# A change to a kernel

A Trainium2 kernel in raw Bass. Each change is traced through the code before it is run; then its result is given, and at the end why.

## The inputs

From the reference program:

~~~python
D_MODEL = 1024
BATCH = 1
SEQ = 512
DEPTH = 2
N_MIXERS = 2
SB_HEADS = 16
SB_HEAD_DIM = D_MODEL // SB_HEADS
Q_BLOCK = 128
HG_EXPAND = 128
HG_HEADS = D_MODEL // HG_EXPAND
HG_KEY_DIM = HG_EXPAND
HG_VAL_DIM = D_MODEL // HG_HEADS
HG_CHUNK = 64
D_FF = 4 * D_MODEL
N_SB = (DEPTH + N_MIXERS - 1) // N_MIXERS
N_HG = DEPTH // N_MIXERS
EPS = 1e-6
CHUNK = 64
CONV_K = 4
GLA_HEADS = 4
GLA_DK = 64
GLA_DV = 128
GLA_QK = GLA_HEADS * GLA_DK
GLA_WIDTH = GLA_HEADS * GLA_DV
GLA_GATE_RANK = 16
GLA_GATE_TEMP = 16.0
DIFF_HEADS = 4
DIFF_DH = 64
DIFF_DV = 2 * DIFF_DH
DIFF_QK = DIFF_HEADS * 2 * DIFF_DH
DIFF_WIDTH = DIFF_HEADS * DIFF_DV
MIX_WIDTH = GLA_WIDTH + DIFF_WIDTH
GLA_CONV_WIDTH = 2 * GLA_QK + GLA_WIDTH
SPLIT_SIZES = (GLA_QK, GLA_QK, GLA_WIDTH, GLA_GATE_RANK, GLA_WIDTH,
               DIFF_QK, DIFF_QK, DIFF_WIDTH, DIFF_WIDTH)
IN_WIDTH = 2 * GLA_QK + 2 * GLA_WIDTH + GLA_GATE_RANK + 2 * DIFF_QK + 2 * DIFF_WIDTH
_drawn_inputs = setup_inputs
def setup_inputs(seed=0):
    out = dict(first_inputs(seed))
    for name, value in second_inputs(seed + 1).items():
        if name != "x":
            out[name + "_2"] = value
    return out
def setup_inputs(seed=0):
    import zlib
    import numpy as np
    out = dict(_drawn_inputs(seed))
    spreads = {}
    factors = {'norm_gains': 2.988,
     'sb_q_gain': 8.0,
     'sb_k_gain': 8.0,
     'hg_norm_gain': 8.0,
     'b_ada_2': 3.701,
     'norm_g_2': 8.0,
     'w_gk_2': 3.286,
     'b_gk_2': 8.0,
     'gla_norm_g_2': 8.0,
     'qn_g_2': 8.0,
     'kn_g_2': 8.0,
     'lam_q1_2': 8.0,
     'lam_k1_2': 8.0,
     'lam_q2_2': 6.952,
     'lam_k2_2': 8.0,
     'diff_norm_g_2': 8.0}
    for name, (base, spread) in spreads.items():
        noise = np.random.default_rng([zlib.crc32(name.encode()), seed]).standard_normal(out[name].shape)
        drawn = base * np.exp(spread * noise) if base else spread * noise
        out[name] = __import__('jax').numpy.asarray(drawn.astype(out[name].dtype))
    for name, factor in factors.items():
        out[name] = (out[name] * factor).astype(out[name].dtype)
    return out
~~~

## The kernel

This version passes the check below. Parts that the changes do not touch are left out, as marked.

~~~python
import math
from contextlib import ExitStack
import numpy as np
import concourse.bass as bass
from concourse import mybir
P = 128
SEQ = 512
D_MODEL = 1024
KT = D_MODEL // P
ST = SEQ // P
D_FF = 4 * D_MODEL
FH = D_FF // 2 // P
EPS = 1e-6
LAM_INIT = [0.8 - 0.6 * math.exp(-0.3 * l) for l in range(2)]
NEG = -1e30
FAR = 1e30
DH = 64
PAIRS = D_MODEL // P
HG_HEADS = D_MODEL // P
CHUNK = 64
NCH = SEQ // CHUNK
DIFF_HEADS = 4
GLA_PAIRS = 2
GATE_RANK = 16
MOD_TILES = 3 * KT
F32 = mybir.dt.float32
F32R = mybir.dt.float32r
I32 = mybir.dt.int32
ALU = mybir.AluOpType
# ... lines 30 to 35 stand in the diff
T_HG = T_MLP0 + 2 * (FH + 2 * KT)
T_HG_O = T_HG + 4 * HG_HEADS
T_MLP1 = T_HG_O + KT
T_B2 = T_MLP1 + 2 * (FH + 2 * KT)
B2_TILES = 1 + 6 * GLA_PAIRS + 4 * DIFF_HEADS + KT
T_END = T_B2 + 2 * B2_TILES
RAW = 4
ADA = 3
UPDATES = 8 * KT
GLA_Q, GLA_K, GLA_V, GLA_R, GLA_Z, DIFF_Q, DIFF_K, DIFF_V, DIFF_Z = 0, 256, 512, 1024, 1040, 1552, 2064, 2576, 3088
B2_COLUMNS = [GLA_R]
for _p in range(GLA_PAIRS):
    B2_COLUMNS += [GLA_Q + P * _p, GLA_K + P * _p, GLA_V + 2 * P * _p, GLA_V + 2 * P * _p + P, GLA_Z + 2 * P * _p,
                   GLA_Z + 2 * P * _p + P]
for _h in range(DIFF_HEADS):
    B2_COLUMNS += [m + P * _h for m in (DIFF_Q, DIFF_K, DIFF_V, DIFF_Z)]
M_ONES, M_HEADS, M_ID, M_KEEP = range(4)
N_MATS = M_KEEP + ST
# ... lines 54 to 83 left out
def build_program(nc, stream, ada_w, x_in, vecs_in, mats_in, lvmask_in, wgk_in, y_out):
    with ExitStack() as ctx:
# ... lines 86 to 100 left out
        mats = sb("mats", [P, N_MATS, P], F32)
# ... lines 102 to 108 left out
        with nc.sbuf_tensor("a_hi1", [P, KT, SEQ], F32R) as a_hi1, nc.sbuf_tensor("a_lo1", [P, KT, SEQ], F32R) as a_lo1:
            pass
        scr2 = sb("scr2", [P, 16, SEQ], F32)
# ... lines 112 to 116 left out
        ps_zt = ctx.enter_context(nc.psum_tensor("ps_zt", [P, 4, SEQ], F32))
        ps_z, ps_t = [ps_zt[:, i] for i in range(3)], ps_zt[:, 3]
# ... lines 119 to 125 left out
        tile_used = sem("tile_used")
# ... lines 127 to 146 left out
        def vec(name, k=0):
            return vecs[:, VC[name] + k:VC[name] + k + 1]
# ... lines 149 to 158 left out
        def split_hi(act, t):
            act.wait_ge(raw_in[raw_slot(t)], raw_count(t))
            if t.rep >= 2:
                act.wait_ge(tile_used, t.of(1, -1))
# ... lines 163 to 171 left out
        def split_lo_dve(dve, t):
            dve.wait_ge(whi_ready, t.of(1, 1))
            dve.wait_ge(wlo_ready, t.v)
            nc.vector.tensor_tensor(w_lo[:, t.rep % 2], raw[:, raw_slot(t)], w_hi[:, t.rep % 2].bitcast(F32),
                                    ALU.subtract).then_inc(wlo_ready, 1)
        def gemm(pe, t, o, rhs, kts, first, last, waits=None, free=None):
# ... lines 178 to 193 left out
            if kts[-1][1] == KT - 1:
                ins.then_inc(tile_used, 1)
# ... lines 196 to 203 left out
        def early_hi(act, n, k, gain):
            act.activation(h_hi[:, k], x[:, k], ACT.Copy, scale=gain(k)).then_inc(hhi_ready, 1)
        def early_lo(dve, n, k, gain):
            dve.wait_ge(hhi_ready, KT * n + k + 1)
            nc.vector.scalar_tensor_tensor(h_lo[:, k], x[:, k], gain(k), h_hi[:, k].bitcast(F32), ALU.mult,
                                           ALU.subtract).then_inc(h_ready, 1)
        def rstd_act(act, n, power=-0.5):
            act.wait_ge(nstat_ready, n + 1)
            act.activation(rstd_x, ps_s[:], ACT.Ln, bias=small[:, 0:1], scale=1.0 / D_MODEL).then_inc(nln_done, 1)
            act.wait_ge(nln_done, n + 1)
            act.activation(rstd_x, rstd_x, ACT.Exp, scale=power).then_inc(nrstd_ready, 1)
# ... lines 215 to 220 left out
        def norm_pe(pe, n):
# ... lines 222 to 225 left out
            nc.tensor.matmul(ps_s[:], mats[:, M_ONES], acc[:], start=True, stop=True).then_inc(nstat_ready, 1)
        def norm_act(act, n, shift):
            rstd_act(act, n)
            for k in range(KT):
                act.wait_ge(h_tmp, KT * (n - 4) + k + 1)
                act.activation(h_hi[:, k], tmp_x[k % 2], ACT.Identity, bias=shift(k)).then_inc(hhi_ready, 1)
        def norm_dve(dve, n, gain, shift, tiles_before):
            dve.wait_ge(nrstd_ready, n + 1)
            nc.vector.memset(acc[:], 0.0).then_inc(acc_zero, 1)
            dve.wait_ge(tile_used, tiles_before)
            for k in range(KT):
# ... lines 237 to 239 left out
                nc.vector.scalar_tensor_tensor(tmp_x[k % 2], x[:, k], gain(k), rstd_x, ALU.mult,
                                               ALU.mult).then_inc(h_tmp, 1)
# ... lines 242 to 244 left out
        def lo_part(dve, n, k, shift):
            dve.wait_ge(hhi_ready, KT * n + k + 1)
            hi = h_hi[:, k].bitcast(F32)
            nc.vector.scalar_tensor_tensor(h_lo[:, k], tmp_x[k % 2], shift(k), hi, ALU.add,
                                           ALU.subtract).then_inc(h_ready, 1)
# ... lines 250 to 252 left out
        def resid_dve(dve, t, d, r, q, gate=None, squares=True, down=False, nxt=None):
            dve.wait_ge(tile_used, t.of(1, 1))
            xd, bank = x[:, d.v], ps_g[(d if down else t).rep % 2][:]
            if down:
                dve.wait_ge(x_ready, r.v)
                nc.vector.tensor_tensor(tmp_x[0], bank, rstd_x, ALU.mult).then_inc(scaled, 1)
# ... lines 259 to 262 left out
            else:
                nc.vector.scalar_tensor_tensor(xd, bank, gate(d), xd, ALU.mult, ALU.add).then_inc(x_ready, 1)
# ... lines 265 to 279 left out
        def prologue_act(act):
            c3 = small[:, 16:24]
            act.wait_ge(matr_ready, 3)
            act.activation(c3, c3, ACT.Exp, scale=-1.0).then_inc(csil_act, 1)
            act.wait_ge(csil_act, 1)
            act.activation(c3, c3, ACT.Ln, bias=1.0).then_inc(csil_act, 1)
            act.wait_ge(csil_dve, 1)
            act.activation(c3, small[:, 24:32], ACT.Exp).then_inc(csil_act, 1)
        def blocks(ap, n):
            return ap.rearrange("p (b n) -> p b n", n=n)
        class Unit:
# ... lines 291 to 294 left out
            def act_square(self, act, n, src):
                if n.rep:
                    act.wait_ge(self.stat_ready, n.v)
                act.activation(self.sq, src, ACT.Square).then_inc(self.sq_ready, 1)
# ... lines 299 to 304 left out
            def act_rstd(self, act, n, used, k):
# ... lines 306 to 308 left out
                act.activation(self.rstd, ps_s[:], ACT.Ln, bias=small[:, 0:1],
                               scale=1.0 / self.width).then_inc(self.ln_done, 1)
                act.wait_ge(self.ln_done, n.of(1, 1))
                act.activation(self.rstd, self.rstd, ACT.Exp, scale=-0.5).then_inc(self.rstd_ready, 1)
        class Turn:
            def __init__(self, name, bank):
                self.bank = bank
                self.src_ready, self.turned, self.done = (sem(name + "_src_ready"), sem(name + "_turned"),
                                                          sem(name + "_done"))
            def pe(self, pe, n, src, ready=None, free=None):
                pe.wait_ge(*(ready or (self.src_ready, n.of(1, 1))))
                if n.rep:
                    pe.wait_ge(self.done, n.v)
# ... lines 322 to 327 left out
            def dve(self, dve, n, dst):
                dve.wait_ge(self.turned, n.of(1, 1))
                nc.vector.tensor_copy(dst, self.bank[:]).then_inc(self.done, 1)
        class LogSig:
            def __init__(self, name, buf):
                self.buf = buf
                self.abs_ready, self.exp_done = sem(name + "_abs_ready"), sem(name + "_exp_done")
                self.ln_ready, self.ready = sem(name + "_ln_ready"), sem(name + "_ready")
            def dve_abs(self, dve, n, src):
                if n.rep:
                    dve.wait_ge(self.ready, n.v)
                absolute(self.buf, src).then_inc(self.abs_ready, 1)
            def act(self, act, n):
                act.wait_ge(self.abs_ready, n.of(1, 1))
                act.activation(self.buf, self.buf, ACT.Exp, scale=-1.0).then_inc(self.exp_done, 1)
                act.wait_ge(self.exp_done, n.of(1, 1))
                act.activation(self.buf, self.buf, ACT.Ln, bias=1.0).then_inc(self.ln_ready, 1)
            def dve_min(self, dve, n, src, dst):
                dve.wait_ge(self.ln_ready, n.of(1, 1))
                return nc.vector.scalar_tensor_tensor(dst, src, 0.0, self.buf, ALU.min,
                                                      ALU.subtract).then_inc(self.ready, 1)
# ... lines 349 to 358 left out
        qk_ready, z_ready, abs_ready, e_done, l_ready = (ev("qk_ready"), ev("z_ready"), ev("abs_ready"),
# ... lines 360 to 384 left out
        def att_pv(pe, b):
            pe.wait_ge(wt_second, b.of(ST, ST))
            pe.wait_ge(wt_first, b.of(ST, ST))
            pe.wait_ge(att_turn.done, b.of(1, 1))
# ... lines 389 to 432 left out
        def att_abs_act(act, a, j):
# ... lines 434 to 437 left out
            act.activation(e_b[j][:, :, 0:w], z_bank[Z_SIDE[j]][:, :, 0:w], ACT.Abs).then_inc(abs_ready, 1)
        def att_log_act(act, a, j):
            e = e_b[j][:, :, 0:P * (j + 1)]
            act.wait_ge(abs_ready, unit(a, j, 1))
# ... lines 442 to 569 left out
        def out_act(act, T, R, Q, squares=True, last=False, nxt=None):
# ... lines 571 to 576 left out
        def out_pool(pool, T, last=False):
            for d in range(KT - 2 if last else KT - 1):
                split_lo(pool, At(T + d + 2))
        def out_dve(dve, T, R, Q, gate=None, squares=True, nxt=None, low=False):
# ... lines 581 to 641 left out
        def ffn_act(act, m, T, n, R, Q, nxt=None):
# ... lines 643 to 645 left out
            for half in range(2):
                for quarter in (2 * half, 2 * half + 1):
                    dst = a_hi0 if quarter % 2 == 0 else a_hi1
                    for j in quarter_loop(act, m, quarter):
                        for k in range(4):
# ... lines 651 to 660 left out
                            act.wait_ge(tile_used, t.of(1, 1))
# ... lines 662 to 665 left out
                            act.activation(dst[:, At(k, j, 4).v], r_b[k % 2], ACT.Square).then_inc(ahi_ready, 1)
# ... lines 667 to 689 left out
        def ffn_dve(dve, m, T, n, R, Q, nxt=None):
# ... lines 691 to 693 left out
            for half in range(2):
                for quarter in (2 * half, 2 * half + 1):
                    hi, lo = (a_hi0, a_lo0) if quarter % 2 == 0 else (a_hi1, a_lo1)
                    for j in quarter_loop(dve, m, quarter):
                        for k in range(4):
# ... lines 699 to 704 left out
                            nc.vector.tensor_tensor(s_b[k % 2], r_b[k % 2], r_b[k % 2],
                                                    ALU.mult).then_inc(asq_ready, 1)
                            dve.wait_ge(asq_ready, u.of(1, 1))
                            dve.wait_ge(ahi_ready, u.of(1, 1))
                            nc.vector.tensor_tensor(lo[:, at], s_b[k % 2], hi[:, at].bitcast(F32),
                                                    ALU.subtract).then_inc(a_ready, 1)
# ... lines 711 to 719 left out
            nc.vector.scalar_tensor_tensor(mod[:, m, KT:2 * KT], mod[:, m, KT:2 * KT], 1.0, g, ALU.add,
                                           ALU.mult).then_inc(mod_ready, 1)
# ... lines 722 to 740 left out
        ORDER_HG = [NL - 1] + list(range(NL - 1))
# ... lines 742 to 783 left out
        def hg_pv_pe(pe, a):
            pe.wait_ge(hsel_done, a.of(8, 8))
            pe.wait_ge(hsi_ready, a.of(2, 2))
            pe.wait_ge(h_turn.done, a.of(1, 1))
# ... lines 788 to 829 left out
        def hg_e_act(act, a, l):
            if l == 7:
# ... lines 832 to 834 left out
                act.activation(kl_b[:, 0:SEQ - P], d_b[1][:, 0:SEQ - P], ACT.Exp, scale=-1.0).then_inc(hkp_ready, 1)
                act.activation(eb_b, bb[a.rep % 2], ACT.Exp).then_inc(heb_ready, 1)
# ... lines 837 to 841 left out
            act.activation(blocks(e2_b[l % 2], n), d[:, :, n:2 * n], ACT.Exp).then_inc(he_ready, 1)
            act.wait_ge(hdk_ready, exp_n(a, l))
            act.wait_ge(hlev_ready, a.of(NL, l if l >= 2 else 0))
            act.activation(blocks(kp_b[l % 2], 2 * n)[:, :, 0:n], d[:, :, 0:n], ACT.Exp,
                           scale=-1.0).then_inc(hkp_ready, 1)
        def hg_front_act(act, g, part):
            act.wait_ge(hu_ready, g.of(4, part + 1))
            if g.rep or part:
                act.wait_ge(h_ls.ready, g.of(3, max(part - 1, 0)))
            act.activation(ls_b, u_b[part % 2], ACT.Abs).then_inc(h_ls.abs_ready, 1)
            h_ls.act(act, g.map(3, max(part - 1, 0)))
        def hg_last_act(act, g, part):
            par = g.rep % 2
            if part == 0:
# ... lines 856 to 858 left out
                act.activation(kk[par], kf_b, ACT.Exp).then_inc(hk_ready, 1)
            else:
                dst, done = (qq[par], hqe_ready) if part == 2 else (sg[par], hsg_ready)
                act.wait_ge(h_ls.ready, g.of(3, part))
                act.activation(dst, dst, ACT.Exp).then_inc(done, 1)
        def hg_act(act, g, a, b):
# ... lines 865 to 893 left out
            if a:
                act.wait_ge(hinter_ready, a.of(2, 1))
                act.wait_ge(hpv_ready, a.v)
                act.activation(si_b[:, 0:SEQ], ps_z[2][:], ACT.Copy).then_inc(hsi_ready, 1)
                act.wait_ge(hinter_ready, a.of(2, 2))
                act.activation(si_b[:, SEQ:SEQ + 2 * P], ps_z[0][:, 0:2 * P], ACT.Copy).then_inc(hsi_ready, 1)
        def hg_front_dve(dve, g, part, stage=0):
# ... lines 901 to 903 left out
            if stage == 0:
                dve.wait_ge(tile_used, t.of(1, part + 1))
# ... lines 906 to 911 left out
                elif g.rep:
                    if part == 0:
                        dve.wait_ge(hq_ready, g.v)
                    else:
                        dve.wait_ge(h_ls.ready, g.of(3))
                nc.vector.tensor_tensor(bank, ps_g[part % 2][:], rstd_x, ALU.mult).then_inc(hu_ready, 1)
# ... lines 918 to 923 left out
            if part == 0:
# ... lines 925 to 928 left out
                dve.wait_ge(h_ls.ready, n.of(1, 1))
                nc.vector.tensor_tensor(kf_b, lf_b, bank, ALU.subtract).then_inc(hkf_ready, 1)
# ... lines 931 to 939 left out
                nc.vector.tensor_tensor(cc[par], bb[par], kf_b, ALU.subtract).then_inc(hc_ready, 1)
# ... lines 941 to 947 left out
        def hg_q_dve(dve, g):
            q = qq[g.rep % 2]
            dve.wait_ge(hqe_ready, g.of(1, 1))
            nc.vector.tensor_tensor(q, q, u_b[0], ALU.mult).then_inc(hq_ready, 1)
        def hg_qk_dve(dve, a, l):
            par = a.rep % 2
            if l == 7:
                dve.wait_ge(heb_ready, a.of(1, 1))
                dve.wait_ge(hinter_ready, a.of(2))
                nc.vector.tensor_tensor(qr_b[:, P:SEQ], qq[par][:, P:SEQ], eb_b[:, P:SEQ],
                                        ALU.mult).then_inc(hqr_ready, 1)
                dve.wait_ge(hkp_ready, exp_n(a, 7))
                nc.vector.tensor_scalar(kv_b[:, 0:P], kl_b[:, 0:P], eb_b[:, 2 * P - 1:2 * P], None,
                                        ALU.mult).then_inc(hqr_ready, 1)
                nc.vector.tensor_scalar(kv_b[:, P:2 * P], kl_b[:, P:2 * P], eb_b[:, 3 * P - 1:3 * P], None,
                                        ALU.mult).then_inc(hqr_ready, 1)
                dve.wait_ge(hqr_ready, a.of(4, 2))
                nc.vector.tensor_scalar(kv_b[:, 2 * P:3 * P], kv_b[:, 0:P], eb_b[:, 3 * P - 1:3 * P], None,
                                        ALU.mult).then_inc(hqr_ready, 1)
# ... lines 967 to 972 left out
            nc.vector.tensor_tensor(blocks(qp_b[l % 2], 2 * n)[:, :, n:2 * n], blocks(qq[par], 2 * n)[:, :, n:2 * n],
                                    blocks(e2_b[l % 2], n), ALU.mult).then_inc(hqk_ready, 1)
        def hg_sel_dve(dve, a, n):
# ... lines 976 to 981 left out
            dst, src, mask = blocks(sd_b, P), blocks(ps_z[n % 3][:], P), lvmask[:, ORDER_HG[n]]
            shape = [P, ST, P]
            if n:
                w = LEVELS[ORDER_HG[n]]
                dst, src = (v.rearrange("p i (b n) -> p i b n", n=2 * w)[:, :, :, w:2 * w] for v in (dst, src))
                mask, shape = blocks(mask, 2 * w)[:, :, w:2 * w], [P, ST, P // (2 * w), w]
            nc.vector.copy_predicated(dst, mask.unsqueeze(1).to_broadcast(shape), src).then_inc(hsel_done, 1)
        def hg_dve(dve, g, a, b):
# ... lines 990 to 1003 left out
            if b:
                dve.wait_ge(h_unit.rstd_ready, b.of(1, 1))
                dve.wait_ge(holo_ready, b.v)
                nc.vector.scalar_tensor_tensor(ot_b, ps_o[:], vec("hgg"), hrstd_b, ALU.mult,
                                               ALU.mult).then_inc(hot_ready, 1)
                dve.wait_ge(hot_ready, b.of(1, 1))
                dve.wait_ge(hsg_ready, b.of(1, 1))
                nc.vector.tensor_tensor(ot_b, ot_b, sg[b.rep % 2], ALU.mult).then_inc(hog_ready, 1)
# ... lines 1012 to 1014 left out
            if b:
                dve.wait_ge(hohi_ready, b.of(1, 1))
                nc.vector.tensor_tensor(a_lo0[:, b.v], ot_b, a_hi0[:, b.v].bitcast(F32),
                                        ALU.subtract).then_inc(holo_ready, 1)
# ... lines 1019 to 1038 left out
        def hg_d_pool(pool, a, l):
# ... lines 1040 to 1042 left out
            if l == 7:
                n = SEQ // P - 1
                nc.gpsimd.tensor_tensor(blocks(d[:, 0:n * P], P), blocks(c[:, 0:n * P], P),
                                        b[:, P - 1:n * P:P].unsqueeze(2).to_broadcast([P, n, P]),
                                        ALU.subtract).then_inc(hdk_ready, 1)
                return
            w = LEVELS[l]
            b, c, d = blocks(b, 2 * w), blocks(c, 2 * w), blocks(d, 2 * w)
            ref = b[:, :, w - 1:w].to_broadcast([P, SEQ // (2 * w), w])
            nc.gpsimd.tensor_tensor(d[:, :, w:2 * w], b[:, :, w:2 * w], ref, ALU.subtract).then_inc(hd_ready, 1)
            nc.gpsimd.tensor_tensor(d[:, :, 0:w], c[:, :, 0:w], ref, ALU.subtract).then_inc(hdk_ready, 1)
        def hg_pool(pool, g, a, b):
            for l in EXP_HG:
                if a: hg_d_pool(pool, a, l)
        ITEMS = [("gla", p) for p in range(GLA_PAIRS)] + [("diff", h) for h in range(DIFF_HEADS)]
        FIRST_TILE = {it: 1 + 6 * it[1] if it[0] == "gla" else 1 + 6 * GLA_PAIRS + 4 * it[1] for it in ITEMS}
        OWN = {"gla": {}, "diff": {1: [("evac", 0)], 2: [("stat", "q")], 3: [("evac", 1)], 4: [("stat", "k")],
# ... lines 1060 to 1079 stand in the diff
                                  10: [("olo", 1)]},
                ("diff", "diff"): {0: [("scores", 0)], 1: [("scores", 1)], 2: [("attn", 0), ("scores", 2)],
                                   4: [("attn", 1), ("scores", 3)], 5: [("attn", 2)], 7: [("attn", 3)],
                                   8: [("pv",), ("square", "o")], 9: [("stat", "o")], 10: [("olo", "o")]}}
        LAST, D2, D3 = ITEMS[-1], ITEMS[-2], ITEMS[-1]
        DRAIN = [step for group in (
            (("out", 0, 0, 2),), (("pv", D2), ("square", "o", D2)), (("scores", 1, D3),), (("soft", 0, D3),),
            (("out", 0, 2, 4),), (("attn", 0, D3),), (("ln", 3, D3), ("stat", "o", D2), ("scores", 2, D3)),
            (("evac2", 3, D3), ("exp", 3, D3), ("soft", 1, D3)), (("out", 0, 4, 6),),
            (("attn", 1, D3), ("evac3", 3, D3), ("scores", 3, D3)), (("olo", "o", D2), ("soft", 2, D3)),
            (("out", 1, 0, 3),), (("attn", 2, D3), ("soft", 3, D3)), (("out", 1, 3, 6),), (("attn", 3, D3),),
            (("out", 0, 6, 7),), (("pv", D3), ("square", "o", D3)), (("out", 1, 6, 7),),
            (("stat", "o", D3), ("olo", "o", D3))
        ) for step in group]
        def schedule():
            steps = [("gemm", 0, 0), ("gemm", 0, 1), ("gate_in",)]
            left = {}
            before = None
            for it in ITEMS + [None]:
                n = 0 if it is None else (12 if it[0] == "gla" else 8)
                due = [list(left.get(i, [])) for i in range(16)]
# ... lines 1101 to 1109 stand in the diff
                        for s in back[i]:
                            due[i].append(s + (before,))
                            if s[0] == "scores":
                                due[i].append(("soft", s[1], before))
                if it == LAST:
                    due[6].append(("scores", 0, it))
                for half in range(n):
                    steps.append(("gemm", FIRST_TILE[it] + half // 2, half % 2))
                    steps += due[half]
                left = {i - n: due[i] for i in range(n, 16) if due[i]}
                if it is None:
                    steps += [("split",)] + DRAIN
                before = it
            return steps
# ... lines 1124 to 1130 stand in the diff
        def swish_n(c, it, l):
            return l * len(SWISH) + SWISH.index((c, it)) + 1
        def item_n(it, l, per=1):
            return (l * (GLA_PAIRS if it[0] == "gla" else DIFF_HEADS) + it[1]) * per
        def parity(it):
            return ITEMS.index(it) % 2
# ... lines 1137 to 1142 stand in the diff
        at_b = scr2[:, 6:10]
        def s_bank(it, j, m):
            return ps_zt[:, 2 * (j % 2) + m] if it == LAST else ps_z[m]
        def t_bank(it, j):
            return ps_zt[:, 2 * (j % 2)] if it == LAST else ps_z[2]
        p_b = [[scr2[:, 10 + 2 * j + m] for m in range(2)] for j in range(2)]
        b_ls, b_turn = LogSig("b_ls", bls_b), Turn("b_turn", ps_t)
        b_unit = Unit("b_unit", M_HEADS, DH, bsq_b, brstd_b)
        cv_first = ev("cv_first")
        bstd_used, bexp_ready, bres_ready, cv_done, dv_ready = (ev("bstd_used"), ev("bexp_ready"), ev("bres_ready"),
                                                                ev("cv_done"), ev("dv_ready"))
        glr_ready, gate_ready, gx_ready, gb_ready = ev("glr_ready"), ev("gate_ready"), ev("gx_ready"), ev("gb_ready")
        gdec_ready, gdec_exp, gdec_end, gk_ready = ev("gdec_ready"), ev("gdec_exp"), ev("gdec_end"), ev("gk_ready")
# ... lines 1156 to 1162 left out
        N_BACK = 2 * GLA_PAIRS + DIFF_HEADS
        def out_n(it, m, l):
            return l * N_BACK + (2 * it[1] + m if it[0] == "gla" else 2 * GLA_PAIRS + it[1])
# ... lines 1166 to 1186 left out
        def silu_src(c, it, l):
            return cv_b[c % 2] if it[0] == "gla" and c < 4 else ps_g[(T_B2 + l * B2_TILES + FIRST_TILE[it] + c) % 2][:]
        def b2_pe(pe, l):
            T = T_B2 + l * B2_TILES
            for s in STEPS:
# ... lines 1192 to 1208 left out
                elif s[0] == "stat":
                    n = nth(STATS, s[1:], l)
# ... lines 1211 to 1213 left out
                    nc.tensor.matmul(ps_s[:], mats[:, stat_src(s[1], it, l)[1]], bsq_b, start=True,
                                     stop=True).then_inc(b_unit.stat_ready, 1)
                elif s[0] == "turn":
                    src = {"k": res[parity(it)][1], 0: res[parity(it)][2], 1: res[parity(it)][3], "v": bvT_b}[s[1]]
                    n = nth(TURNS, s[1:], l)
                    if s[1] == "k":
                        pe.wait_ge(gk_ready, item_n(it, l) + 1)
                    elif s[1] in (0, 1):
                        pe.wait_ge(bres_ready, swish_n(2 + s[1], it, l))
                    else:
                        pe.wait_ge(dv_ready, item_n(it, l) + 1)
                    if n.v:
                        pe.wait_ge(b_turn.done, n.v)
                    for i in range(ST):
                        ts = slice(P * i, P * i + P)
# ... lines 1229 to 1235 stand in the diff
                            ins = nc.tensor.matmul(
                                ps_z[c % 2][DH * m:DH * m + DH, P * (c // 2):P * (c // 2) + P],
                                ktok_b[r, P * (c // 2) + DH * m:P * (c // 2) + DH * m + DH],
                                vtok_b[m][r, P * (c // 2):P * (c // 2) + P], start=True, stop=True,
                                skip_group_check=True)
                    ins.then_inc(gu_ready, 1)
                elif s[0] == "read":
                    n = item_n(it, l)
                    pe.wait_ge(gs_ready, (n + 1) * NCH)
                    pe.wait_ge(bog_ready, out_n(it, 0, l))
                    pe.wait_ge(bres_ready, swish_n(0, it, l))
                    for c in range(NCH):
                        cs = slice(CHUNK * c, CHUNK * c + CHUNK)
                        for m in range(2):
                            r = slice(DH * m, DH * m + DH)
                            ins = nc.tensor.matmul((ps_o if m == 0 else ps_z[2])[:, cs], st_b[r, P * c:P * c + P],
                                                   res[parity(it)][0][r, cs], start=True, stop=True)
                            if c == NCH - 1:
                                ins.then_inc(go_ready, 1)
                elif s[0] == "scores":
                    j, w = s[1], P * (s[1] + 1)
                    pe.wait_ge(bstd_used, nth(STATS, ("k", it), l).v + 1)
# ... lines 1258 to 1260 left out
                    elif j == 1:
                        pe.wait_ge(dat_ready, n)
                        pe.wait_ge(b_turn.done, nth(TURNS, ("v", it), l).v + 1)
                    else:
                        pe.wait_ge(dat_ready, n + j - 1)
                    for m in range(2):
                        r = slice(DH * m, DH * m + DH)
                        nc.tensor.matmul(s_bank(it, j, m)[:, 0:w], res[parity(it)][0][r, P * j:P * j + P],
                                         res[parity(it)][1][r, 0:w], start=True, stop=True).then_inc(ds_ready, 1)
                elif s[0] == "attn":
# ... lines 1271 to 1274 left out
                    for i in range(j + 1):
                        ts = slice(P * i, P * i + P)
                        ins = nc.tensor.transpose(t_bank(it, j)[:, ts], p_b[j % 2][0][:, ts], mats[:, M_ID])
                    ins.then_inc(dturned, 1)
                elif s[0] == "pv":
                    pe.wait_ge(dat_ready, (item_n(it, l) + 1) * ST)
                    pe.wait_ge(bog_ready, out_n(it, 0, l))
                    for i in range(ST):
                        ins = nc.tensor.matmul(ps_o[:, P * i:SEQ], res[parity(it)][2][:, P * i:P * i + P],
                                               at_b[:, i, P * i:SEQ], start=(i == 0), stop=(i == ST - 1))
                    ins.then_inc(dpv_ready, 1)
        def b2_act(act, l):
            T = T_B2 + l * B2_TILES
            for s in STEPS:
                it = s[-1]
                if s[0] == "gemm" and s[2] == 0 and s[1]:
                    split_hi(act, At(T + s[1] + 1))
                elif s[0] == "gate_in":
                    act.wait_ge(tile_used, T + 1)
                    act.activation(glr_b[0:GATE_RANK], ps_g[T % 2][0:GATE_RANK], ACT.Copy).then_inc(glr_ready, 1)
                elif s[0] == "split":
                    split_hi(act, At(T + B2_TILES - KT + 1))
# ... lines 1297 to 1305 stand in the diff
                    if swish_n(c, it, l) > 2:
                        act.wait_ge(bres_ready, swish_n(c, it, l) - 2)
                    act.activation(cv_b[c % 2], ps_g[(T + FIRST_TILE[it] + c) % 2][:], ACT.Copy,
                                   scale=vec(f"conv{l}", 3 * KT + conv_tile(c, it))).then_inc(cv_first, 1)
                elif s[0] == "ln":
                    b_ls.act(act, nth(SILUS, s[1:], l))
                elif s[0] == "exp":
                    act.wait_ge(b_ls.ready, nth(SILUS, s[1:], l).v + 1)
                    dst = res[parity(it)][s[1]]
                    act.activation(dst, dst, ACT.Exp).then_inc(bexp_ready, 1)
                elif s[0] == "evac" and it[0] == "diff" and s[1] < 3:
                    tile = FIRST_TILE[it] + s[1]
                    act.wait_ge(tile_used, T + tile + 1)
                    bank = ps_g[(T + tile) % 2][:]
                    if s[1] < 2:
                        b_unit.act_square(act, nth(STATS, ("qk"[s[1]], it), l), bank)
                    else:
                        n = nth(TURNS, ("v", it), l)
                        if n.v:
                            act.wait_ge(b_turn.turned, n.v)
                        act.activation(bvT_b, bank, ACT.Copy).then_inc(dv_ready, 1)
                elif s[0] == "square":
                    n = nth(STATS, s[1:], l)
                    src, mat, width = stat_src(s[1], it, l)
                    if s[1] in (0, 1):
                        act.wait_ge(go_ready, item_n(it, l, 2) + s[1] + 1)
                        b_unit.act_square(act, n, src[:])
                    elif s[1] == "o":
                        act.wait_ge(dpv_ready, item_n(it, l) + 1)
# ... lines 1335 to 1343 left out
                elif s[0] == "decay":
                    act.wait_ge(gdec_ready, item_n(it, l) + 1)
                    act.activation(dec_b, dec_b, ACT.Exp, scale=-1.0 / 16).then_inc(gdec_exp, 1)
                    act.wait_ge(gs_ready, item_n(it, l) * NCH)
                    act.activation(sml[:, 0:NCH], gb_b[it[1]][:, CHUNK - 1:SEQ:CHUNK], ACT.Exp,
                                   scale=1.0 / 16).then_inc(gdec_end, 1)
                elif s[0] == "scores":
                    j, w = s[1], P * (s[1] + 1)
                    for m in range(2):
                        n = (item_n(it, l) * ST + j) * 2 + m
                        act.wait_ge(dneg_ready, n + 1)
                        if n >= 4:
                            act.wait_ge(dattn_ready, (n - 2) // 2)
                            act.wait_ge(dturned, (n - 2) // 2)
                        k = 2 * j + m
                        act.activation(p_b[j % 2][m][:, 0:w], s_bank(it, j, m)[:, 0:w], ACT.Exp, bias=sml[:, 24 + k:25 + k],
                                       accum_out=sml[:, 32 + k:33 + k]).then_inc(dexp_ready, 1)
                elif s[0] == "attn" and it == LAST:
                    j, n = s[1], item_n(it, l) * ST + s[1]
                    act.wait_ge(dturned, n + 1)
                    act.wait_ge(dpv_ready, item_n(it, l))
# ... lines 1365 to 1389 stand in the diff
                    src = silu_src(c, it, l)
                    dve.wait_ge(cv_first, (l * GLA_PAIRS + it[1]) * 4 + c + 1)
                    done = (l * GLA_PAIRS + it[1]) * 12 + 3 * c
                    for tap in range(1, 4):
                        if tap > 1:
                            dve.wait_ge(cv_done, done + tap - 1)
# ... lines 1396 to 1406 stand in the diff
                elif s[0] == "evac3":
                    b2_silu_dve(dve, l, s[1], it, silu_src(s[1], it, l))
                elif s[0] == "stat":
                    n = nth(STATS, s[1:], l).v
                    src = stat_src(s[1], it, l)[0]
                    dve.wait_ge(b_unit.rstd_ready, n + 1)
                    if s[1] in ("q", "k"):
                        gain = vec(f"qn{l}") if s[1] == "q" else small[:, 3 + l:4 + l]
                        nc.vector.scalar_tensor_tensor(res[parity(it)]["qk".index(s[1])], src[:], gain, brstd_b,
                                                       ALU.mult, ALU.mult).then_inc(bstd_used, 1)
                        continue
                    m = s[1] if it[0] == "gla" else 0
                    k = out_n(it, m, l)
                    gain = vec(f"gla_g{l}") if it[0] == "gla" else small[:, 5 + l:6 + l]
                    dve.wait_ge(bolo_ready, k)
                    nc.vector.scalar_tensor_tensor(bot_b, src[:], gain, brstd_b, ALU.mult,
                                                   ALU.mult).then_inc(bstd_used, 1)
                    dve.wait_ge(bstd_used, n + 1)
                    z = res[parity(it)][4 + m] if it[0] == "gla" else res[parity(it)][3]
                    nc.vector.tensor_tensor(bot_b, bot_b, z, ALU.mult).then_inc(bog_ready, 1)
                elif s[0] == "olo":
                    k = out_n(it, s[1] if it[0] == "gla" else 0, l)
                    dve.wait_ge(bohi_ready, k + 1)
                    nc.vector.tensor_tensor(a_lo0[:, k % N_BACK], bot_b, a_hi0[:, k % N_BACK].bitcast(F32),
                                            ALU.subtract).then_inc(bolo_ready, 1)
                elif s[0] == "turn":
                    dst = {"k": ktok_b, 0: vtok_b[0], 1: vtok_b[1], "v": res[parity(it)][2]}[s[1]]
                    b_turn.dve(dve, nth(TURNS, s[1:], l), dst)
                elif s[0] == "decay2":
# ... lines 1436 to 1442 stand in the diff
                    dve.wait_ge(gdec_end, n + 1)
                    dve.wait_ge(go_ready, 2 * n)
                    for c in range(NCH):
                        u = ps_z[c % 2][:, P * (c // 2):P * (c // 2) + P]
                        if c == 0:
                            nc.vector.tensor_copy(st_b[:, 0:P], u).then_inc(gs_ready, 1)
                        else:
                            dve.wait_ge(gs_ready, n * NCH + c)
                            nc.vector.scalar_tensor_tensor(st_b[:, P * c:P * c + P], st_b[:, P * (c - 1):P * c],
                                                           sml[:, c:c + 1], u, ALU.mult, ALU.add).then_inc(gs_ready, 1)
                elif s[0] == "scores":
                    j, w = s[1], P * (s[1] + 1)
                    for m in range(2):
                        n = (item_n(it, l) * ST + j) * 2 + m
# ... lines 1457 to 1459 left out
                        nc.vector.memset(z[0:CHUNK, w - CHUNK:w], NEG).then_inc(dmask_ready, 1)
# ... lines 1461 to 1463 left out
                        nc.vector.tensor_scalar(sml[:, 24 + k:25 + k], sml[:, 16 + k:17 + k], -1.0, None,
                                                ALU.mult).then_inc(dneg_ready, 1)
                elif s[0] == "soft":
# ... lines 1467 to 1472 left out
                    nc.vector.tensor_scalar(p0, p0, r0, None, ALU.mult).then_inc(dp_ready, 1)
# ... lines 1474 to 1476 left out
                    nc.vector.tensor_scalar(r1, r1, sml[:, 48 + l:49 + l], None, ALU.mult).then_inc(dscale_ready, 1)
                    dve.wait_ge(dp_ready, n + 1)
                    dve.wait_ge(dscale_ready, n + 1)
                    nc.vector.scalar_tensor_tensor(p0, p1, r1, p0, ALU.mult, ALU.add).then_inc(dattn_ready, 1)
                elif s[0] == "attn" and it != LAST:
                    j, n = s[1], item_n(it, l) * ST + s[1]
                    dve.wait_ge(dturned, n + 1)
                    dve.wait_ge(dpv_ready, item_n(it, l))
# ... lines 1485 to 1487 left out
        def b2_pool(pool, l):
            T = T_B2 + l * B2_TILES
            for s in STEPS:
# ... lines 1491 to 1494 left out
                elif s[0] == "decay":
                    it = s[-1]
                    pool.wait_ge(gb_ready, (l * 2 + it[1] + 1) * NCH)
                    pool.wait_ge(gk_ready, item_n(it, l))
                    g = blocks(gb_b[it[1]], CHUNK)
                    nc.gpsimd.tensor_tensor(blocks(dec_b, CHUNK), g,
                                            g[:, :, CHUNK - 1:CHUNK].to_broadcast([P, NCH, CHUNK]),
                                            ALU.subtract).then_inc(gdec_ready, 1)
# ... lines 1503 to 1506 left out
        def _(sp):
# ... lines 1508 to 1513 left out
            sp.dma_start(mats[:], mats_in.rearrange("p (m f) -> p m f", f=P)).then_inc(mats_in_sem, 16)
# ... lines 1515 to 1572 left out
        def _(dve):
# ... lines 1574 to 1576 left out
            nc.vector.tensor_scalar(small[:, 1:2], vec("kg"), float(DH) ** -0.5, None, ALU.mult).then_inc(matr_ready, 1)
            c = vecs[:, VC["c"]:VC["c"] + KT]
            absolute(small[:, 16:24], c).then_inc(matr_ready, 1)
            for l in range(2):
# ... lines 1581 to 1584 left out
                nc.vector.tensor_tensor(sml[:, 52 + 2 * l:54 + 2 * l], q, k, ALU.mult).then_inc(matr_ready, 1)
            dve.wait_ge(csil_act, 2)
            nc.vector.scalar_tensor_tensor(small[:, 24:32], c, 0.0, small[:, 16:24], ALU.min,
                                           ALU.subtract).then_inc(csil_dve, 1)
# ... lines 1589 to 1595 left out
            nc.vector.tensor_tensor(csil, c, small[:, 16:24], ALU.mult).then_inc(csil_dve, 1)
            dve.wait_ge(csil_act, 4)
            for l in range(2):
# ... lines 1599 to 1601 left out
                nc.vector.tensor_tensor(sml[:, 48 + l:49 + l], sml[:, 57 + 2 * l:58 + 2 * l], sml[:, 60:61],
                                        ALU.subtract).then_inc(lam_ready, 1)
# ... lines 1604 to 1609 left out
            nc.vector.memset(scr2[:, 4:9], 0.0).then_inc(hzero, 1)
# ... lines 1611 to 1631 left out
def lay_out(np, a):
# ... lines 1633 to 1670 left out
    mats = np.stack([r == r + 0 * c, r // DH == c // DH, r == c] + keep,
# ... lines 1672 to 1693 left out
~~~

## The check

Each version is built for the chip and then run in the instruction-level simulator with its race detector on. The run must end, and the outputs must be finite and agree with the reference within bounds. A version can fail by a data race, a semaphore race, a deadlock, NaN or inf, wrong values, a read of memory that it has not written, or a refusal by the build. The simulator fills memory that was never written with NaN and refuses most reads of bytes that still belong to an earlier tile. The race detector takes semaphore waits and drains, with what follows from them, as order. Queue order serves between TensorE's matmuls and transposes, except in the row-tile case below; on another engine it does not order a compute instruction's write after an earlier compute instruction's read, whatever the distance. It also counts as data races, when nothing orders them, two engines on one PSUM bank and 32-partition quadrant, reads included; two matmuls from different row tiles of one tiling mode into one bank and quadrant; and two Pool instructions in which different Q7 cores both read or both write the same 16 partitions, the cores being counted from each operand's start partition. A wait on an engine's compute instruction covers its earlier compute instructions. Most reads of SBUF or PSUM bytes last written under another tensor's name are refused, padding included.

## Change 1, to the kernel above

~~~diff
--- before.py
+++ after.py
@@ -30,6 +30,7 @@
 ACT = mybir.ActivationFunctionType
 AX = mybir.AxisListType
 EXP_LN = "natural_log_exp_and_others"
+SILU = "silu_and_others"
 T_ATT = 0
 T_ATT_O = T_ATT + 3 * PAIRS
 T_MLP0 = T_ATT_O + KT
@@ -1060,20 +1061,13 @@
                                    5: [("evac", 2)], 6: [("turn", "v")], 7: [("evac", 3)],
                                    8: [("ln", 3), ("evac2", 3), ("exp", 3)], 9: [("evac3", 3)]}}
         for _c in range(4):
-            OWN["gla"].setdefault(2 * _c + 1, []).extend([("taps", _c), ("evac", _c)])
-            OWN["gla"].setdefault(2 * _c + 2, []).append(("ln", _c))
-            OWN["gla"].setdefault(2 * _c + 3, []).append(("evac2", _c))
-            OWN["gla"][2 * _c + 4] = [("exp", _c), ("evac3", _c)]
-        for _i in (1, 3, 5, 7, 9):
-            OWN["gla"][_i].sort(key=lambda s: ("taps", "evac2", "evac").index(s[0]))
+            OWN["gla"].setdefault(2 * _c + 1, []).append(("taps", _c))
+            OWN["gla"][2 * _c + 3] = [("silu", _c)]
         for _c in range(4, 6):
-            OWN["gla"].setdefault(2 * _c + 1, []).append(("evac", _c))
-            OWN["gla"].setdefault(2 * _c + 2, []).extend([("ln", _c), ("evac2", _c), ("exp", _c)])
-            OWN["gla"].setdefault(2 * _c + (3 if _c == 4 else 2), []).insert(0 if _c == 4 else 3, ("evac3", _c))
-        BACK = {("gla", "gla"): {0: [("decay",)], 1: [("decay2",)], 2: [("turn", 0)], 4: [("turn", 1)],
-                                 6: [("turn", "k")], 8: [("update",)], 10: [("read",), ("square", 0)],
-                                 11: [("stat", 0), ("square", 1)], 12: [("olo", 0)], 13: [("stat", 1)],
-                                 14: [("olo", 1)]},
+            OWN["gla"].setdefault(2 * _c + 1, []).append(("silu", _c))
+        BACK = {("gla", "gla"): {0: [("turn", 0)], 1: [("turn", "k")], 2: [("turn", 1)], 4: [("update",)],
+                                 6: [("read",)], 8: [("square", 0)], 12: [("stat", 0), ("square", 1)],
+                                 13: [("olo", 0), ("stat", 1)], 14: [("olo", 1)]},
                 ("gla", "diff"): {0: [("decay",)], 1: [("decay2",), ("turn", 0)], 2: [("turn", 1)],
                                   3: [("turn", "k")], 4: [("update",)], 6: [("read",), ("square", 0)],
                                   7: [("stat", 0), ("square", 1)], 8: [("olo", 0)], 9: [("stat", 1)],
@@ -1101,9 +1095,14 @@
                 if it:
                     for i in OWN[it[0]]:
                         due[i] += [s + (it,) for s in OWN[it[0]][i]]
-                    if it[0] == "gla":
-                        due[0].append(("gate", it[1]))
-                        due[1].insert(0, ("gate2", it[1]))
+                    if it == ITEMS[0]:
+                        due[0] += [("gate", p) for p in range(GLA_PAIRS)]
+                        due[1].insert(0, ("gate2", 0))
+                        due[2] += [("gate2", 1), ("decay", it)]
+                        due[3].insert(0, ("functions", SILU))
+                        due[6].append(("decay2", it))
+                    elif it == ITEMS[GLA_PAIRS]:
+                        due[0].insert(0, ("functions", EXP_LN))
                 if before and it:
                     back = BACK[before[0], it[0]]
                     for i in back:
@@ -1124,7 +1123,7 @@
         STEPS = schedule()
         STATS = [s[1:] for s in STEPS if s[0] == "stat"]
         TURNS = [s[1:] for s in STEPS if s[0] == "turn"]
-        SWISH = [s[1:] for s in STEPS if s[0] == "evac3"]
+        SWISH = [s[1:] for s in STEPS if s[0] in ("silu", "evac3")]
         SILUS = [s if s[0] == "gate" else s[1:] for s in STEPS if s[0] == "gate" or s[1:] in SWISH and s[0] == "evac"]
         def nth(order, key, l):
             return At(l * len(order) + order.index(key))
@@ -1137,6 +1136,7 @@
         res = [[scr[:, 6 * i + k] for k in range(6)] for i in range(2)]
         cv_b, bls_b, gx_b, glr_b = [scr[:, 12], scr[:, 13]], scr[:, 14], scr[:, 15], scr[:, 16]
         gb_b = [scr2[:, 0], scr2[:, 1]]
+        gx_b, gls_b = [gx_b, scr2[:, 14]], [bls_b, scr2[:, 15]]
         bsq_b, brstd_b, bot_b, bvT_b = (scr2[:, 2 + i] for i in range(4))
         dec_b, ktok_b, vtok_b = scr2[:, 6], scr2[:, 7], [scr2[:, 8], scr2[:, 9]]
         st_b = scr2[:, 10:12].rearrange("p a s -> p (a s)")
@@ -1229,7 +1229,7 @@
                         ins = nc.tensor.transpose(ps_t[:, ts], src[:, ts], mats[:, M_ID])
                     ins.then_inc(b_turn.turned, 1)
                 elif s[0] == "update":
-                    pe.wait_ge(b_turn.done, nth(TURNS, ("k", it), l).v + 1)
+                    pe.wait_ge(b_turn.done, max(nth(TURNS, (t, it), l).v for t in ("k", 0, 1)) + 1)
                     for c in range(NCH):
                         r = slice(CHUNK * (c % 2), CHUNK * (c % 2) + CHUNK)
                         for m in range(2):
@@ -1297,9 +1297,25 @@
                 elif s[0] == "gate":
                     p = s[1]
                     act.wait_ge(gate_ready, l * 2 + p + 1)
-                    act.wait_ge(gb_ready, (l * 2 + p) * NCH)
-                    act.activation(gx_b, ps_z[p][:], ACT.Identity, bias=vec(f"b_gk{l}", p)).then_inc(gx_ready, 1)
-                    b_ls.act(act, nth(SILUS, s, l))
+                    n = nth(SILUS, s, l).v
+                    act.wait_ge(gb_ready, l * 2 * NCH)
+                    act.activation(gx_b[p], ps_z[p][:], ACT.Identity, bias=vec(f"b_gk{l}", p)).then_inc(gx_ready, 1)
+                    act.wait_ge(gx_ready, l * 2 + p + 1)
+                    act.wait_ge(b_ls.ready, n - p)
+                    act.activation(gls_b[p], gx_b[p], ACT.Abs).then_inc(b_ls.abs_ready, 1)
+                    act.wait_ge(b_ls.abs_ready, n + 1)
+                    act.activation(gls_b[p], gls_b[p], ACT.Exp, scale=-1.0).then_inc(b_ls.exp_done, 1)
+                    act.wait_ge(b_ls.exp_done, n + 1)
+                    act.activation(gls_b[p], gls_b[p], ACT.Ln, bias=1.0).then_inc(b_ls.ln_ready, 1)
+                elif s[0] == "functions":
+                    act.preload_act_table_set(s[1])
+                elif s[0] == "silu":
+                    c = s[1]
+                    if c < 4:
+                        act.wait_ge(cv_done, (l * GLA_PAIRS + it[1]) * 12 + 3 * c + 3)
+                    else:
+                        act.wait_ge(tile_used, T + FIRST_TILE[it] + c + 1)
+                    act.activation(res[parity(it)][c], silu_src(c, it, l), ACT.Silu).then_inc(bres_ready, 1)
                 elif s[0] == "taps":
                     c = s[1]
                     act.wait_ge(tile_used, T + FIRST_TILE[it] + c + 1)
@@ -1365,25 +1381,22 @@
                     act.activation(at_b[:, 0:j + 1, P * j:P * j + P], blocks(t_bank(it, j)[:, 0:P * (j + 1)], P),
                                    ACT.Copy).then_inc(dat_ready, 1)
         def b2_silu_dve(dve, l, c, it, src):
-            dve.wait_ge(bexp_ready, swish_n(c, it, l))
+            dve.wait_ge(bexp_ready, item_n(it, l) + 1)
             dst = res[parity(it)][c]
-            scale = float(DH) ** -0.5 if it[0] == "gla" and c == 0 else 1.0
-            nc.vector.scalar_tensor_tensor(dst, dst, scale, src, ALU.mult, ALU.mult).then_inc(bres_ready, 1)
+            nc.vector.tensor_tensor(dst, dst, src, ALU.mult).then_inc(bres_ready, 1)
         def b2_dve(dve, l):
             T = T_B2 + l * B2_TILES
             for s in STEPS:
                 it = s[-1]
-                if s[0] == "gate":
-                    p, n = s[1], nth(SILUS, s, l)
-                    dve.wait_ge(gx_ready, l * 2 + p + 1)
-                    b_ls.dve_abs(dve, n, gx_b)
-                elif s[0] == "gate2":
+                if s[0] == "gate2":
                     p, n = s[1], nth(SILUS, ("gate", s[1]), l)
-                    b_ls.dve_min(dve, n, gx_b, gx_b)
+                    dve.wait_ge(b_ls.ln_ready, n.v + 1)
+                    nc.vector.scalar_tensor_tensor(gx_b[p], gx_b[p], 0.0, gls_b[p], ALU.min,
+                                                   ALU.subtract).then_inc(b_ls.ready, 1)
                     dve.wait_ge(b_ls.ready, n.v + 1)
                     for c in range(NCH):
                         cs = slice(CHUNK * c, CHUNK * c + CHUNK)
-                        nc.vector.tensor_tensor_scan(gb_b[p][:, cs], mats[:, M_ONES, 0:CHUNK], gx_b[:, cs], 0.0,
+                        nc.vector.tensor_tensor_scan(gb_b[p][:, cs], mats[:, M_ONES, 0:CHUNK], gx_b[p][:, cs], 0.0,
                                                      ALU.mult, ALU.add).then_inc(gb_ready, 1)
                 elif s[0] == "taps":
                     c, bank = s[1], ps_g[(T + FIRST_TILE[it] + s[1]) % 2]
@@ -1396,11 +1409,9 @@
                         nc.vector.scalar_tensor_tensor(src[:, tap:SEQ], bank[:, 0:SEQ - tap],
                                                        vec(f"conv{l}", (3 - tap) * KT + conv_tile(c, it)),
                                                        src[:, tap:SEQ], ALU.mult, ALU.add).then_inc(cv_done, 1)
-                elif s[0] == "evac" and (it[0] == "gla" or s[1] == 3):
+                elif s[0] == "evac" and s[1] == 3:
                     c = s[1]
                     dve.wait_ge(tile_used, T + FIRST_TILE[it] + c + 1)
-                    if it[0] == "gla" and c < 4:
-                        dve.wait_ge(cv_done, (l * GLA_PAIRS + it[1]) * 12 + 3 * c + 3)
                     b_ls.dve_abs(dve, nth(SILUS, (c, it), l), silu_src(c, it, l))
                 elif s[0] == "evac2":
                     b_ls.dve_min(dve, nth(SILUS, s[1:], l), silu_src(s[1], it, l), res[parity(it)][s[1]])
@@ -1436,7 +1447,8 @@
                     dve.wait_ge(gdec_exp, item_n(it, l) + 1)
                     dve.wait_ge(bres_ready, swish_n(1, it, l))
                     k = res[parity(it)][1]
-                    nc.vector.tensor_tensor(k, k, dec_b, ALU.mult).then_inc(gk_ready, 1)
+                    nc.vector.scalar_tensor_tensor(k, k, float(DH) ** -0.5, dec_b, ALU.mult,
+                                                   ALU.mult).then_inc(gk_ready, 1)
                 elif s[0] == "update":
                     n = item_n(it, l)
                     dve.wait_ge(gu_ready, n + 1)
~~~

### Trace

1. Hunks in order.
 - A constant `SILU` names a table set.
 - `OWN["gla"]` becomes taps at halves 1, 3, 5, 7 and silu at 3, 5, 7, 9, 9, 11. The ("gla","gla") `BACK` row is re-timed and loses decay and decay2.
 - `schedule` puts both gates, both gate2, decay and decay2 into the first item, plus two `functions` steps.
 - `SWISH` also takes silu steps.
 - `gx_b` and `gls_b` become pairs using `scr2[:, 14]` and `scr2[:, 15]`.
 - PE update waits on the latest of three turns.
 - ACT gets a new gate body, `functions` and `silu`.
 - `b2_silu_dve` waits on another `bexp_ready` count and drops the scale. DVE loses gate and the gla evac.
 - decay2 multiplies k by `DH ** -0.5`.

2. Step lists by hand. gla0: half 0 gate 0, gate 1; half 1 gate2 0, taps 0; half 2 gate2 1, decay; half 3 functions SILU, silu 0, taps 1; half 5 silu 1, taps 2; half 6 decay2; half 7 silu 2, taps 3; half 9 silu 3, silu 4; half 11 silu 5. gla1 interleaves turn 0, turn k, turn 1 at halves 0, 1, 2, update at 4, read at 6, square 0 at 8. Entries 12 to 14 spill to diff0 halves 0 to 2, ahead of diff0's own steps. diff0 half 0 is functions EXP_LN, stat 0 and square 1 of gla0, decay of gla1.

3. Does ACT run Exp or Ln while the silu set is chosen? Between the two `functions` steps ACT runs Silu, Copy and Square. decay of gla0 is at half 2, before the first. stat 0 (Ln, Exp) comes after the second. The Trainium skill's "ScalarE: Activation LUTs" says cheap functions sit in every set, and that a back-end pass adds a load before activations needing one. No wrong table arises. The exact set name's validity is not shown.

4. New memory. `scr2` has 16 slots, so 14 and 15 exist; `p_b` ends at 13 and `st_b` at 11. `scr2` takes bytes released by `a_hi1` and `a_lo1`: 16 slots of 2 KiB, so slots 14 and 15 lie over `a_lo1`'s last two. Is a stale name read? ACT writes `gx_b[1]` by Identity and `gls_b[1]` by Abs over all SEQ columns before any read. PE's last reads of those MLP bytes precede `tile_used >= T + 1`, on which gate_in waits. This access is ordered.

5. Gate chain, l = 0: `SILUS` is gate 0, gate 1, then four diff entries. For p = 1, n = 1: ACT waits `b_ls.ready >= 0`, `abs_ready >= 2`, `exp_done >= 2`, none requiring DVE. For l = 1, n = 6 and 7: `b_ls.ready >= 6` in both, equal to the six DVE mins of layer 0, and `gb_ready >= 16`, all scans. Thus reuse of both pairs is ordered. `abs_ready` now has two incrementing engines. DVE's diff0 abs first waits `b_ls.ready >= 2`, which follows ACT's two increments; layer 1's ACT increment follows all six. Counts cannot mix.

6. PSUM for both gates together. Gate matmuls write `ps_z[0]` and `ps_z[1]`; the PE gate waits are left out. The `glr_ready` data they need comes after ACT's earlier reads of layer 0's score banks, and DVE's reads there precede ACT's through `dneg_ready`. The later update writes these banks after `b_turn.done`; DVE ran gate2 1 first, which waited `ln_ready >= 2`, after ACT's Identity reads. No bank conflict appears.

7. gx data on DVE: gate2 waits `ln_ready >= n + 1`, and a wait on ACT covers its earlier Identity. The min is followed by `b_ls.ready >= n.v + 1` before the scan. RAW is closed.

8. Convolution and silu. For c = 0, silu waits `cv_done >= 3`; c = 3 waits 12; gla1 c = 0 waits 15. Those are the last tap counts. taps c = 2 waits `bres_ready >= 1`, which is silu 0; ACT issued silu 0 at half 3, taps 2 at half 5. gla1 c = 1 has swish_n 8 and waits 6, silu 5 at half 11, already issued. DVE writes `cv_b` only after `cv_first`, behind the older silu. Silu 4 waits `tile_used` for its tile, whose second half is gemm half 9: issued just before it.

9. Does `SWISH` keep its order? Before, evac3 ran 0..5 per gla item, then diff; now silu runs 0..5, then diff. All 16 positions are equal, so left-out PE release waits using `swish_n` keep their meaning. A release of `ps_g` by `bres_ready` now covers ACT's read. The gemm release lines are left out.

10. `bres_ready` increments: 12 from ACT, then DVE's diff0 evac3, which waits `bexp_ready >= 1` from ACT after silu 5. `bexp_ready` is now only raised by diff items: diff h in layer l waits 4l + h + 1, exact.

11. Decay circle check. ACT decay at half 2 needs Pool, Pool needs `gb_ready >= 8`, from DVE gate2 0 at half 1, needing ACT gate 0. DVE taps 0 needs ACT taps 0 at half 1, before decay. gate2 1 needs gate 1 at half 0. decay2 needs `bres_ready >= 2`, silu 1 at half 5. No cycle. Pool's gla1 decay waits `gk_ready >= 1`, so `dec_b` is free; `sml[:, 0:NCH]` waits `gs_ready >= 8`.

12. Turns and update. Order 0, k, 1; update's max picks turn 1, so all three copies are done. gla1's DVE turn copies wait on `turned`, behind PE's gla0 update, so `ktok_b` and `vtok_b` are free. Before gla1's update PE sees DVE turns that follow the gla0 state reads of `ps_z`.

13. `ps_o` and `ps_z[2]` now stay live until diff0 halves 0 and 1. gla1's read comes at diff0 half 6 and waits `bog_ready >= 2`: both stats done. `bsq_b`: square 0, stat 0, square 1, stat 1, then diff0's evac 0; left entries come first in half 1, so STATS order fits. `bot_b`: olo 0 precedes stat 1.

14. Gate operands: stat reads `res[..][4 + m]`, now from ACT, after `rstd_ready`, which ACT raised after silu 5. PE read and turns wait `bres_ready` or `gk_ready`. Writes of `res` in layer 1 follow `tile_used` of the new layer, past layer 0's readers.

15. Values: the factor 1/8 moves from q to k. The state is linear in k and the output linear in q, so the read is unchanged ahead of its norm. Silu equals the former exp(logsigmoid) times source. The diff scale was already 1.0. decay2's operands are all SBUF; `b2_silu_dve` has one PSUM input.

16. Weighing: no fault found. The riskiest new access is ACT's layer-1 write of the gate pairs, closed by `act.wait_ge(b_ls.ready, n - p)` and `act.wait_ge(gb_ready, l * 2 * NCH)`. What remains open is the unseen gemm and gate waits on PE and the builder's acceptance of the set name and Silu. The forecast is a pass.

Verdict before the run: it passes the check (chance of passing: 80 in 100).

### Result

The version passed the check. It also gave the right result on a Trainium2 chip.

## Why change 1 passed

A near version failed with a data race:

~~~text
RaceCondition: Single-core race (core 0)
READ(scr2) without proper synchronization with prior op WRITE(scr2) which is DVE instruction #1071, but this READ is only synchronized with DVE instructions through #1070.
Prior Instruction I-14335 : DVE TensorCopy wait:S[b_turn_turned]>=3 out=[dt.float32@scr2_set+4608:[[8192, 128], [1, 512]]] in=[dt.float32@ps_zt_set+1536:[[2048, 128], [1, 512]]]  update:S[b_turn_done]++1
[cut]
~~~

From that version to this one:

~~~diff
--- before.py
+++ after.py
@@ -1230,5 +1230,5 @@
                     ins.then_inc(b_turn.turned, 1)
                 elif s[0] == "update":
-                    pe.wait_ge(b_turn.done, nth(TURNS, ("k", it), l).v + 1)
+                    pe.wait_ge(b_turn.done, max(nth(TURNS, (t, it), l).v for t in ("k", 0, 1)) + 1)
                     for c in range(NCH):
                         r = slice(CHUNK * (c % 2), CHUNK * (c % 2) + CHUNK)
@@ -1382,5 +1382,5 @@
                                    ACT.Copy).then_inc(dat_ready, 1)
         def b2_silu_dve(dve, l, c, it, src):
-            dve.wait_ge(bexp_ready, swish_n(c, it, l))
+            dve.wait_ge(bexp_ready, item_n(it, l) + 1)
             dst = res[parity(it)][c]
             nc.vector.tensor_tensor(dst, dst, src, ALU.mult).then_inc(bres_ready, 1)
~~~

The change reorders the value and key turns. In the new ("gla","gla") row the copies go `("turn", 0)`, `("turn", "k")`, `("turn", 1)`, so "k" is no longer last. The PE "update" reads `ktok_b`, `vtok_b[0]` and `vtok_b[1]`. It is safe only if its wait covers the last copy, and the line `max(nth(TURNS, (t, it), l).v for t in ("k", 0, 1)) + 1` does that: 3 for the first item. In the old order 0, 1, "k", the count for "k" already covered all three.

The near version kept the "k" count, 2 for the first item. Its message names a DVE TensorCopy waiting `b_turn_turned` >= 3 and writing `scr2_set+4608`. Since 4608 = 9 * 512, that is `scr2[:, 9]`, `vtok_b[1]`, the third turn. The reading instruction is cut; it is likely the update matmul of m = 1. The second line that differs, the `bexp_ready` wait, does not touch this buffer. It mends another fault that the message does not report: `swish_n` asks for 13 at the first diff item, while only the diff items' "exp" steps still raise `bexp_ready`, 8 times over both layers, so that wait could never be met.

The deciding rule comes from the message and the check: a read in SBUF of what another engine's compute instruction wrote needs a wait that reaches the writer's own increment or that of a later compute instruction of its engine, or an order that follows from other waits and drains, and a wait for an earlier one alone does not cover it.

The gate pairs are held by `act.wait_ge(b_ls.ready, n - p)` and `act.wait_ge(gb_ready, l * 2 * NCH)`. Every load of the silu set lies between the last Exp of "decay" in the first item and the `("functions", EXP_LN)` step before "stat" needs Ln.

The trace in hindsight. The forecast was right. Step 12 decided it: order 0, "k", 1, and the max picks turn 1, the place where the near version raced. Steps 5 and 7 closed the new gate buffers: counts 0 and 0 in layer 0, 6 and 6 in layer 1, `gb_ready` 16. Steps 6 and 9 leaned on left-out PE gate and gemm waits. Step 3 left the set name open. The pass settles these for the build and the simulator, and the correct chip result covers the table sets on that run.

To carry over. When a schedule change permutes steps that share one counting semaphore, recompute every consumer's wait from the producer that now comes last, and check that it covers each buffer the consumer reads.
